# A change to a kernel

A Trainium2 kernel in Tile. Each change is traced through the code before it is run; then its result is given, and at the end why.

## The inputs

From the reference program:

~~~python
D_MODEL = 2048
BATCH = 1
SEQ = 256
DEPTH = 1
MEM_LEN = 256
HEAD_DIM = 128
H_HGRN = 6
H_FOX = 6
H_MEM = 4
W_HGRN = H_HGRN * HEAD_DIM
W_FOX = H_FOX * HEAD_DIM
W_MEM = H_MEM * HEAD_DIM
D_FF = 128 * ((8 * D_MODEL // 3 + 127) // 128)
CHUNK = 64
Q_BLOCK = 128
N_BRANCH = 3
EPS = 1e-6
IN_SIZES = (W_HGRN, W_HGRN, W_HGRN, W_HGRN,
            W_FOX, W_FOX, W_FOX, H_FOX,
            W_MEM)
IN_COLS = sum(IN_SIZES)
IN_SPLITS = tuple(int(s) for s in np.cumsum(IN_SIZES)[:-1])
kernel_name = "hybrid_hgrn2_fox_mem_macaron"
_drawn_inputs = setup_inputs
def setup_inputs(seed: int = 0) -> dict:
    key = jax.random.key(seed)
    ks = jax.random.split(key, 32)
    L = DEPTH
    def dense(k, fan_in, fan_out):
        return jax.random.normal(k, (L, fan_in, fan_out), jnp.float32) * fan_in ** -0.5
    def gain(k, n):
        return 1.0 + 0.05 * jax.random.normal(k, (L, n), jnp.float32)
    return {
        "x": jax.random.normal(ks[0], (BATCH, SEQ, D_MODEL), jnp.float32),
        "mem": jax.random.normal(ks[1], (BATCH, MEM_LEN, D_MODEL), jnp.float32),
        "ffn1_pre": gain(ks[2], D_MODEL),
        "ffn1_post": gain(ks[3], D_MODEL),
        "ffn1_wg": dense(ks[4], D_MODEL, D_FF),
        "ffn1_wu": dense(ks[5], D_MODEL, D_FF),
        "ffn1_wd": dense(ks[6], D_FF, D_MODEL),
        "mix_pre": gain(ks[7], D_MODEL),
        "mix_post": gain(ks[8], D_MODEL),
        "mem_norm": gain(ks[9], D_MODEL),
        "w_in": dense(ks[10], D_MODEL, IN_COLS),
        "hgrn_lb": 0.1 * jax.random.normal(ks[11], (DEPTH + 1, W_HGRN), jnp.float32),
        "hgrn_gnorm": gain(ks[12], W_HGRN),
        "fox_fb": 1.0 + 0.1 * jax.random.normal(ks[13], (L, H_FOX), jnp.float32),
        "w_mem_kv": dense(ks[14], D_MODEL, 2 * W_MEM),
        "w_hgrn_out": dense(ks[15], W_HGRN, D_MODEL),
        "w_fox_out": dense(ks[16], W_FOX, D_MODEL),
        "w_mem_out": dense(ks[17], W_MEM, D_MODEL),
        "w_gate": dense(ks[18], D_MODEL, N_BRANCH * D_MODEL),
        "w_o": dense(ks[19], D_MODEL, D_MODEL),
        "ffn2_pre": gain(ks[20], D_MODEL),
        "ffn2_post": gain(ks[21], D_MODEL),
        "ffn2_wg": dense(ks[22], D_MODEL, D_FF),
        "ffn2_wu": dense(ks[23], D_MODEL, D_FF),
        "ffn2_wd": dense(ks[24], D_FF, D_MODEL),
    }
def setup_inputs(seed=0):
    import zlib
    import numpy as np
    out = dict(_drawn_inputs(seed))
    spreads = {}
    factors = {'mem_norm': 8.0, 'hgrn_lb': 64.0, 'fox_fb': 192.768, 'ffn2_post': 3.498, 'hgrn_gnorm': 8.0}
    for name, (base, spread) in spreads.items():
        noise = np.random.default_rng([zlib.crc32(name.encode()), seed]).standard_normal(out[name].shape)
        drawn = base * np.exp(spread * noise) if base else spread * noise
        out[name] = __import__('jax').numpy.asarray(drawn.astype(out[name].dtype))
    for name, factor in factors.items():
        out[name] = (out[name] * factor).astype(out[name].dtype)
    return out
~~~

## The kernel

This version passes the check below.

~~~python
from contextlib import ExitStack
import numpy as np
import concourse.bass as bass
import concourse.tile as tile
from concourse import mybir
from concourse._compat import with_exitstack
F32 = mybir.dt.float32
F32R = mybir.dt.float32r
I32 = mybir.dt.int32
AF = mybir.ActivationFunctionType
ALU = mybir.AluOpType
AX = mybir.AxisListType
PSUM = bass.MemoryType.PSUM
P = 128
D = 2048
T = 256
KD = D // P
DFF = 5504
EPS = 1e-6
HD = 128
QS = float(HD) ** -0.5
W3 = 384
LEVELS = (1, 2, 4, 8, 16, 32, 64)
N_SLOT = 20
N_TMP = 7
N_RAW = 3
N_SPLIT = 6
N_ACC = 5
N_TP = 3
BIG = 6
def constants():
    ident = np.eye(P, dtype=np.float32)
    r = np.arange(P)
    causal = np.where(r[None, :] <= r[:, None], 0.0, -3.0e38).astype(np.float32)
    masks = np.zeros((P, len(LEVELS), 64), np.int32)
    for i, m in enumerate(LEVELS):
        node = np.arange(64) // m
        masks[:, i, :] = ((r[:, None] // (2 * m)) == node[None, :]) & ((r[:, None] % (2 * m)) < m)
    return {
        "c_ident": ident,
        "c_causal": causal,
        "c_masks": masks.reshape(P, len(LEVELS) * 64),
    }
@with_exitstack
def layer(ctx: ExitStack, tc: tile.TileContext, a, out: bass.AP):
    nc = tc.nc
    V, S, G, PE = nc.vector, nc.scalar, nc.gpsimd, nc.tensor
    const = ctx.enter_context(tc.tile_pool(name="const", bufs=1))
    pool = ctx.enter_context(tc.tile_pool(name="pool", bufs=2))
    psp = ctx.enter_context(tc.tile_pool(name="psp", bufs=1, space=PSUM))
    dram = ctx.enter_context(tc.tile_pool(name="dram", bufs=1, space=bass.MemoryType.DRAM))
    uid = [0]
    def nm(s):
        uid[0] += 1
        return f"{s}_{uid[0]}"
    def slot(shape, dt=F32, s="s"):
        return pool.tile(shape, dt, tag="slot", bufs=N_SLOT, name=nm(s))
    def tmp(shape, s="t"):
        return pool.tile(shape, F32, tag="tmp", bufs=N_TMP, name=nm(s))
    def small(shape, s="sm"):
        return pool.tile(shape, F32, tag="small", bufs=24, name=nm(s))
    def acc(w):
        return psp.tile([P, 512], F32, tag="acc", bufs=N_ACC, name=nm("acc"))[:, :w]
    def tp(*shape):
        n = int(np.prod(shape))
        t = psp.tile([P, 512], F32, tag="tp", bufs=N_TP, name=nm("tp"))[:, :n]
        if len(shape) == 2:
            t = t.rearrange("p (a b) -> p a b", b=shape[1])
        return t
    def f32(ap):
        return ap.bitcast(F32)
    ident = const.tile([P, P], F32, name="ident")
    S.dma_start(out=ident, in_=a["c_ident"])
    warm = const.tile([P, P], F32, name="warm")
    V.memset(warm, 0.0)
    at = {}
    def columns(rows, q):
        n_row = sum(n for _, n in rows)
        vrow = const.tile([n_row, P], F32, name=nm("vrow"))
        vec = const.tile([P, n_row], F32, name=nm("vec"))
        o = 0
        for name, n in rows:
            q.dma_start(out=vrow[o:o + n, :], in_=a[name].rearrange("l (r c) -> (l r) c", c=P))
            at[name] = (vec, o)
            o += n
        def turn():
            pv = tp(n_row)
            PE.transpose(pv, vrow, ident[:n_row, :n_row])
            V.tensor_copy(vec, pv)
        return turn
    turn_first = columns([("mem_norm", 16), ("ffn1_pre", 16)], S)
    turn_rest = columns([("mix_pre", 16), ("ffn2_pre", 16), ("hgrn_lb", 12), ("hgrn_gnorm", 6)], G)
    def col(name, i, n):
        vec, o = at[name]
        return vec[:, o + i:o + i + n]
    causal = const.tile([P, P], F32, name="causal")
    masks = const.tile([P, len(LEVELS), 64], I32, name="masks")
    fb = const.tile([6, 1], F32, name="fb")
    def rsqrt(ss, d, n=1, factor=1.0):
        v, s, r, b, q = (small([P, n]) for _ in range(5))
        V.tensor_scalar(v, ss, 1.0 / d, EPS, ALU.mult, ALU.add)
        S.activation(s, v, AF.Sqrt)
        V.reciprocal(r, s)
        if n == 1:
            V.tensor_scalar(b, r, r, v, ALU.mult, ALU.mult)
            V.tensor_scalar(b, b, -0.5, 1.5, ALU.mult, ALU.add)
            V.tensor_scalar(q, r, b, factor, ALU.mult, ALU.mult)
        else:
            V.tensor_tensor(b, r, r, ALU.mult)
            V.tensor_tensor(b, b, v, ALU.mult)
            V.tensor_scalar(b, b, -0.5, 1.5, ALU.mult, ALU.add)
            V.tensor_tensor(q, r, b, ALU.mult)
        return q
    def sumsq(src, dst):
        j = tmp([P, 512], "junk")
        S.activation(j[:, :src.shape[-1]], src, AF.Square, accum_out=dst)
    def split(hi, lo, src):
        S.activation(hi, src, AF.Copy)
        V.tensor_tensor(lo, src, f32(hi), ALU.subtract)
    def transposed(src, n):
        p = tp(n, P)
        for i in range(n):
            PE.transpose(p[:, i, :], src[:, i * P:(i + 1) * P], ident)
        return p
    def split_T(hi, lo, src, n, gain=None):
        p = transposed(src, n)
        if gain is None:
            split(hi, lo, p)
            return
        for i in range(n):
            g = gain[:, i:i + 1]
            S.activation(hi[:, i, :], p[:, i, :], AF.Copy, scale=g)
            V.scalar_tensor_tensor(lo[:, i, :], p[:, i, :], g, f32(hi[:, i, :]), ALU.mult, ALU.subtract)
    def linear(lhs, nk, chunks, evac, head=2, tail=4, by_chunk=None, before=None, kb=None):
        width = sum(w for _, _, w in chunks)
        kb = kb or max(1, 2048 // width)
        kh = max(1, 1024 // width)
        span = []
        for _, _, w in chunks:
            o = span[-1].stop if span else 0
            span.append(slice(o, o + w))
        parts = {}
        def load(k0, n):
            raw = pool.tile([P, 2048], F32, tag="raw", bufs=N_RAW, name=nm("raw"))[:, :n * width]
            raw = raw.rearrange("p (k c) -> p k c", c=width)
            off = 0
            runs = []
            for W, c, w in chunks:
                if runs and runs[-1][0] is W and runs[-1][1] + runs[-1][2] == c:
                    runs[-1][2] += w
                else:
                    runs.append([W, c, w])
            for W, c, w in runs:
                src = W[k0 * P:(k0 + n) * P, c:c + w].rearrange("(k p) c -> p k c", p=P)
                nc.sync.dma_start(out=raw[:, :, off:off + w], in_=src)
                off += w
            for j in range(0, n, kh):
                m = min(kh, n - j)
                hi = pool.tile([P, 1024], F32R, tag="whi", bufs=N_SPLIT, name=nm("whi"))[:, :m * width]
                lo = pool.tile([P, 1024], F32R, tag="wlo", bufs=N_SPLIT, name=nm("wlo"))[:, :m * width]
                hi = hi.rearrange("p (k c) -> p k c", c=width)
                lo = lo.rearrange("p (k c) -> p k c", c=width)
                split(hi, lo, raw[:, j:j + m, :])
                for i in range(m):
                    parts[k0 + j + i] = (hi[:, i, :], lo[:, i, :])
        batches = [min(head, nk)]
        while sum(batches) < nk:
            left = nk - sum(batches)
            batches.append(left if left <= tail else min(2, left - tail))
        loaded = 0
        ps = [None, None]
        k0 = 0
        for bi, nb in enumerate(batches):
            last = bi == len(batches) - 1
            if before is not None:
                before(k0)
            while loaded < k0 + nb:
                n = min(kb, nk - loaded)
                load(loaded, n)
                loaded += n
            for t in range(2):
                if bi == 0:
                    ps[t] = [acc(w) for _, _, w in chunks]
                whole = [list(range(len(chunks)))]
                for cs in ([[c] for c in whole[0]] if last and by_chunk else whole):
                    for k in range(k0, k0 + nb):
                        lh, ll = lhs(k, t)
                        wh, wl = parts[k]
                        for c in cs:
                            sl = span[c]
                            PE.matmul(ps[t][c], lh, wh[:, sl], start=(k == 0), stop=False)
                            PE.matmul(ps[t][c], lh, wl[:, sl], start=False, stop=False)
                        for c in cs:
                            PE.matmul(ps[t][c], ll, wh[:, span[c]], start=False, stop=(k == nk - 1))
                    if last and by_chunk:
                        by_chunk(t, cs[0], ps[t][cs[0]])
                if last:
                    evac(t, ps[t])
            k0 += nb
    def new_uT():
        r = []
        for t in range(2):
            h = pool.tile([P, KD, P], F32R, tag=f"uh{t}", bufs=1, name=nm("uh"))
            l = pool.tile([P, KD, P], F32R, tag=f"ul{t}", bufs=1, name=nm("ul"))
            r.append((h, l))
        return r
    def from_uT(u):
        return lambda k, t: (u[t][0][:, k, :], u[t][1][:, k, :])
    def gain_rows(g):
        t = [slot([P, 1024], F32, "gp") for _ in range(2)]
        for h in range(2):
            G.dma_start(out=t[h], in_=g[0, h * 1024:(h + 1) * 1024].partition_broadcast(P))
        return t
    def closer(y, gp, factor, resid, keep, gname, final):
        ss = [small([P, 4], "ss") for _ in range(2)]
        xr = [[slot([P, 1024], F32, "xr") for _ in range(2)] for _ in range(2)]
        for t in range(2):
            for h in range(2):
                G.dma_start(out=xr[t][h], in_=resid[t * P:(t + 1) * P, h * 1024:(h + 1) * 1024])
        u = new_uT() if final is None else None
        rstd = {}
        def part(tiles, t, c):
            return tiles[t][c // 2][:, (c % 2) * 512:(c % 2) * 512 + 512]
        def chunk(t, c, ps, partial):
            yc = part(y, t, c)
            gc = gp[c // 2][:, (c % 2) * 512:(c % 2) * 512 + 512]
            sc = ss[t][:, c:c + 1]
            if partial:
                V.tensor_tensor(yc, ps, yc, ALU.add)
                sumsq(yc, sc)
                V.tensor_tensor(yc, yc, gc, ALU.mult)
            else:
                sumsq(ps, sc)
                V.tensor_tensor(yc, ps, gc, ALU.mult)
        def post(t):
            s1 = small([P, 1])
            V.tensor_reduce(s1, ss[t], AX.X, ALU.add)
            r = rsqrt(s1, D, 1, factor)
            s2 = small([P, 4], "ss2")
            for c in range(4):
                yc = part(y, t, c)
                V.scalar_tensor_tensor(yc, yc, r, part(xr, t, c), ALU.mult, ALU.add)
                rows, cols = slice(t * P, (t + 1) * P), slice(c * 512, (c + 1) * 512)
                if final is not None:
                    nc.sync.dma_start(out=final[rows, cols], in_=yc)
                    continue
                ks = slice(4 * c, 4 * c + 4)
                split_T(u[t][0][:, ks, :], u[t][1][:, ks, :], yc, 4, col(gname, 4 * c, 4))
                sumsq(yc, s2[:, c:c + 1])
                G.dma_start(out=keep[rows, cols], in_=yc)
            if final is None:
                s3 = small([P, 1])
                V.tensor_reduce(s3, s2, AX.X, ALU.add)
                rstd[t] = rsqrt(s3, D)
        return chunk, post, u, rstd
    PARTS = [(0, 15), (15, 29), (29, 43)]
    def ffn(u, r, wg, wu, wd, gpost, resid, keep, gname, final):
        y = None
        for pi, (f0, f1) in enumerate(PARTS):
            hT = {}
            for f in range(f0, f1, 4):
                n = min(4, f1 - f)
                w = n * P
                hh = slot([P, 4, 2, P], F32R, "hh")
                hl = slot([P, 4, 2, P], F32R, "hl")
                for i in range(n):
                    hT[f + i] = (hh[:, i], hl[:, i])
                def evac(t, ps, hh=hh, hl=hl, n=n, w=w):
                    sg = tmp([P, 512], "sg")[:, :w]
                    S.activation(sg, ps[0], AF.Silu, scale=r(t))
                    h = tmp([P, 512], "h")[:, :w]
                    V.scalar_tensor_tensor(h, ps[1], r(t), sg, ALU.mult, ALU.mult)
                    split_T(hh[:, :n, t, :], hl[:, :n, t, :], h, n)
                linear(from_uT(u), KD, [(wg, f * P, w), (wu, f * P, w)], evac, head=BIG if f == 0 else 2)
            if y is None:
                y = [[slot([P, 1024], F32, "y") for _ in range(2)] for _ in range(2)]
            last = pi == len(PARTS) - 1
            if last:
                chunk, post, un, rn = closer(y, gain_rows(gpost), 0.5, resid, keep, gname, final)
            for half in range(2):
                def by_chunk(t, i, ps, half=half):
                    c = 2 * half + i
                    yc = y[t][half][:, i * 512:(i + 1) * 512]
                    if last:
                        chunk(t, c, ps, True)
                    elif pi == 0:
                        S.activation(yc, ps, AF.Copy)
                    else:
                        V.tensor_tensor(yc, ps, yc, ALU.add)
                def evac2(t, ps, half=half):
                    if last and half == 1:
                        post(t)
                closing = last and half == 1
                linear(lambda k, t: (hT[f0 + k][0][:, t, :], hT[f0 + k][1][:, t, :]), f1 - f0,
                       [(wd[f0 * P:f1 * P], half * 1024, 512), (wd[f0 * P:f1 * P], half * 1024 + 512, 512)], evac2,
                       tail=BIG if closing else 4, by_chunk=by_chunk)
        return un, rn
    W = {k: a[k][0] for k in ("ffn1_wg", "ffn1_wu", "ffn1_wd", "w_in", "w_mem_kv", "w_hgrn_out", "w_fox_out",
                              "w_mem_out", "w_gate", "w_o", "ffn2_wg", "ffn2_wu", "ffn2_wd")}
    x_in = a["x"][0]
    mem_in = a["mem"][0]
    x1 = dram.tile([T, D], F32, name="x1")
    x2 = dram.tile([T, D], F32, name="x2")
    cbuf = dram.tile([6, T], F32, name="cbuf")
    def prepare(src, c, t, gname, hi, lo, s2):
        xc = tmp([P, 512], "x0")
        nc.sync.dma_start(out=xc, in_=src[t * P:(t + 1) * P, c * 512:(c + 1) * 512])
        split_T(hi, lo, xc, 4, col(gname, 4 * c, 4))
        sumsq(xc, s2[:, c:c + 1])
    def pre_rstd(s2):
        s3 = small([P, 1])
        V.tensor_reduce(s3, s2, AX.X, ALU.add)
        r = pool.tile([P, 1], F32, tag="rstd", bufs=16, name=nm("rstd"))
        V.tensor_copy(r, rsqrt(s3, D))
        return r
    mT = [(slot([P, 4, 2, P], F32R, "mh"), slot([P, 4, 2, P], F32R, "ml")) for _ in range(4)]
    s_mem = [small([P, 4], "ss2") for _ in range(2)]
    s_x = [small([P, 4], "ss2") for _ in range(2)]
    rmem, r0 = {}, {}
    u0 = new_uT()
    mkT = slot([P, 4, T], F32, "mkT")
    mv = slot([P, 2, 512], F32, "mv")
    wp = tp(P)
    for _ in range(9):
        PE.matmul(wp, warm, warm, start=True, stop=True)
    turn_first()
    def before_kv(k):
        if k % 4 == 0:
            c = k // 4
            for t in range(2):
                prepare(mem_in, c, t, "mem_norm", mT[c][0][:, :, t, :], mT[c][1][:, :, t, :], s_mem[t])
                if c == 3:
                    rmem[t] = pre_rstd(s_mem[t])
        elif k in (6, 10):
            t = (k - 6) // 4
            for c in range(4):
                ks = slice(4 * c, 4 * c + 4)
                prepare(x_in, c, t, "ffn1_pre", u0[t][0][:, ks, :], u0[t][1][:, ks, :], s_x[t])
            r0[t] = pre_rstd(s_x[t])
    def evac_kv(t, ps):
        k = tmp([P, 512], "mk")
        S.activation(k, ps[0], AF.Copy, scale=rmem[t])
        S.activation(mv[:, t, :], ps[1], AF.Copy, scale=rmem[t])
        p = transposed(k, 4)
        V.tensor_copy(mkT[:, :, t * P:(t + 1) * P], p)
    linear(lambda k, t: (mT[k // 4][0][:, k % 4, t, :], mT[k // 4][1][:, k % 4, t, :]), KD,
           [(W["w_mem_kv"], 0, 512), (W["w_mem_kv"], 512, 512)], evac_kv, before=before_kv, kb=1)
    turn_rest()
    u1, st1 = ffn(u0, lambda t: r0[t], W["ffn1_wg"], W["ffn1_wu"], W["ffn1_wd"], a["ffn1_post"], x_in, x1,
                  "mix_pre", None)
    rm = []
    for t in range(2):
        r = pool.tile([P, 2], F32, tag="rstd", bufs=16, name=nm("rstd"))
        V.tensor_copy(r[:, 0:1], st1[t])
        V.tensor_scalar(r[:, 1:2], st1[t], QS, None, ALU.mult)
        rm.append(r)
    def rx(t):
        return rm[t][:, 0:1]
    G.dma_start(out=causal, in_=a["c_causal"])
    G.dma_start(out=masks, in_=a["c_masks"].rearrange("p (l c) -> p l c", c=64))
    G.dma_start(out=fb, in_=a["fox_fb"].rearrange("l h -> h l"))
    lb = const.tile([P, 6], F32, name="lb")
    oml = const.tile([P, 6], F32, name="oml")
    l0, l1 = col("hgrn_lb", 0, 6), col("hgrn_lb", 6, 6)
    mx, e0, e1 = small([P, 6]), small([P, 6]), small([P, 6])
    V.tensor_tensor(mx, l0, l1, ALU.max)
    V.tensor_tensor(e0, l0, mx, ALU.subtract)
    V.tensor_tensor(e1, l1, mx, ALU.subtract)
    S.activation(e0, e0, AF.Exp)
    S.activation(e1, e1, AF.Exp)
    V.tensor_tensor(e1, e1, e0, ALU.add)
    V.reciprocal(e1, e1)
    V.tensor_tensor(lb, e0, e1, ALU.mult)
    V.tensor_scalar(oml, lb, -1.0, 1.0, ALU.mult, ALU.add)
    w_in = W["w_in"]
    lu = from_uT(u1)
    oT = {}
    def proj(chunks, evac, head=2):
        linear(lu, KD, [(w_in, c, w) for c, w in chunks], evac, head=head)
    mqT = slot([P, 4, T], F32, "mqT")
    def evac_mq(t, ps):
        q = tmp([P, 512], "mq")
        S.activation(q, ps[0], AF.Copy, scale=rx(t))
        p = transposed(q, 4)
        V.tensor_copy(mqT[:, :, t * P:(t + 1) * P], p)
    proj([(5382, 512)], evac_mq, head=12)
    om = slot([P, 2, 512], F32, "om")
    for h in range(4):
        sc = tp(2, T)
        for t in range(2):
            PE.matmul(sc[:, t, :], mqT[:, h, t * P:(t + 1) * P], mkT[:, h, :], start=True, stop=True)
        m2 = small([P, 2])
        V.tensor_reduce(m2, sc, AX.X, ALU.max)
        V.tensor_scalar(m2, m2, -QS, None, ALU.mult)
        rs = small([P, 2])
        p = tmp([P, 2, T], "mp")
        for t in range(2):
            S.activation(p[:, t, :], sc[:, t, :], AF.Exp, bias=m2[:, t:t + 1], scale=QS, accum_out=rs[:, t:t + 1])
        pt = transposed(p.rearrange("p t m -> p (t m)"), 4)
        pT = tmp([P, 4, P], "mpT")
        V.tensor_copy(pT, pt)
        ov = tp(2, P)
        for t in range(2):
            for m in range(2):
                PE.matmul(ov[:, t, :], pT[:, 2 * t + m, :], mv[:, m, h * P:(h + 1) * P], start=(m == 0), stop=(m == 1))
        V.reciprocal(rs, rs)
        V.tensor_tensor(om[:, :, h * P:(h + 1) * P], ov, rs.unsqueeze(2).broadcast_to([P, 2, P]), ALU.mult)
    omh, oml_ = slot([P, 4, 2, P], F32R, "omh"), slot([P, 4, 2, P], F32R, "oml")
    for t in range(2):
        split_T(omh[:, :, t, :], oml_[:, :, t, :], om[:, t, :], 4)
    for i in range(4):
        oT["mem", i] = (omh[:, i], oml_[:, i])
    def hgrn(half):
        c0 = half * W3
        h0 = 3 * half
        q = slot([P, 3, T], F32, "hq")
        g = slot([P, 3, T], F32, "hg")
        k = slot([P, 3, T], F32, "hk")
        sf = slot([P, 3, T], F32, "hS")
        v = slot([P, 2, W3], F32, "hv")
        og = slot([P, 2, W3], F32, "hog")
        def silu(dst, ps, t):
            s = tmp([P, 512], "sig")[:, :W3]
            S.activation(s, ps, AF.Sigmoid, scale=rx(t))
            V.scalar_tensor_tensor(dst, ps, rx(t), s, ALU.mult, ALU.mult)
        def evac_qf(t, ps):
            ts = slice(t * P, (t + 1) * P)
            qt = tmp([P, 512], "qt")[:, :W3]
            silu(qt, ps[0], t)
            ft = tmp([P, 512], "ft")[:, :W3]
            S.activation(ft, ps[1], AF.Sigmoid, scale=rx(t))
            p = transposed(qt, 3)
            S.activation(q[:, :, ts], p, AF.Copy)
            p = transposed(ft, 3)
            for i in range(3):
                V.tensor_scalar(g[:, i, ts], p[:, i, :], oml[:, h0 + i:h0 + i + 1], lb[:, h0 + i:h0 + i + 1],
                                ALU.mult, ALU.add)
        def evac_vo(t, ps):
            S.activation(v[:, t, :], ps[0], AF.Copy, scale=rx(t))
            silu(og[:, t, :], ps[1], t)
        proj([(c0, W3), (768 + c0, W3)], evac_qf)
        proj([(1536 + c0, W3), (2304 + c0, W3)], evac_vo)
        V.tensor_scalar(k, g, -1.0, 1.0, ALU.mult, ALU.add)
        V.memset(sf, 1.0)
        A = slot([P, 3, 2, P], F32, "hA")
        for j in range(2):
            js = slice(j * P, (j + 1) * P)
            dg = tp(3, P)
            for i in range(3):
                PE.matmul(dg[:, i, :], k[:, i, js], q[:, i, js], start=True, stop=True)
            V.tensor_tensor(A[:, :, j, :], dg, ident.unsqueeze(1).broadcast_to([P, 3, P]), ALU.mult)
        Aoff = tmp([P, 3, P], "Aoff")
        for li, m in enumerate((*LEVELS, P)):
            nb = P // m
            gv = g.rearrange("p h (n r) -> p (h n) r", r=2 * m)
            sv = sf.rearrange("p h (n r) -> p (h n) r", r=2 * m)
            qv = q.rearrange("p h (n r) -> p (h n) r", r=2 * m)
            Q = tmp([P, 3, P], "hQ")
            V.tensor_tensor(Q.rearrange("p h (n r) -> p (h n) r", r=m), qv[:, :, m:], gv[:, :, m:], ALU.mult)
            if m == 1:
                K = k
            else:
                K = slot([P, 3, T], F32, "hK")
                if m < P:
                    V.tensor_tensor(K, k, sf, ALU.mult)
                else:
                    V.tensor_tensor(K[:, :, :P], k[:, :, :P], sf[:, :, :P], ALU.mult)
            if m == P:
                of = tp(3, P)
                for i in range(3):
                    PE.matmul(of[:, i, :], K[:, i, :P], Q[:, i, :], start=True, stop=True)
                V.tensor_copy(Aoff, of)
                break
            L = tp(6, 64)
            for i in range(3):
                for j in range(2):
                    PE.matmul(L[:, 2 * i + j, :], K[:, i, j * P:(j + 1) * P], Q[:, i, j * 64:(j + 1) * 64],
                              start=True, stop=True)
            Av = A.rearrange("p h j (n r) -> p (h j) n r", r=2 * m)[:, :, :, m:]
            Lv = L.rearrange("p b (n r) -> p b n r", r=m)
            Mv = masks[:, li, :].rearrange("p (n r) -> p n r", r=m).unsqueeze(1).broadcast_to([P, 6, 64 // m, m])
            V.copy_predicated(Av, Mv, Lv)
            shape = [P, 3 * nb, m]
            V.tensor_tensor(sv[:, :, :m], sv[:, :, :m], gv[:, :, 2 * m - 1:].broadcast_to(shape), ALU.mult)
            V.tensor_tensor(gv[:, :, m:], gv[:, :, m:], gv[:, :, m - 1:m].broadcast_to(shape), ALU.mult)
        oh, ol = slot([P, 3, 2, P], F32R, "ohh"), slot([P, 3, 2, P], F32R, "ohl")
        for t in range(2):
            op = tp(3, P)
            for i in range(3):
                vs = slice(i * P, (i + 1) * P)
                if t == 0:
                    PE.matmul(op[:, i, :], A[:, i, 0, :], v[:, 0, vs], start=True, stop=True)
                else:
                    PE.matmul(op[:, i, :], Aoff[:, i, :], v[:, 0, vs], start=True, stop=False)
                    PE.matmul(op[:, i, :], A[:, i, 1, :], v[:, 1, vs], start=False, stop=True)
            sq = tmp([P, 3, P], "osq")
            S.activation(sq, op, AF.Square)
            s3 = small([P, 3])
            V.tensor_reduce(s3, sq, AX.X, ALU.add)
            r3 = rsqrt(s3, HD, 3)
            on = tmp([P, 3, P], "on")
            V.tensor_tensor(on, op, r3.unsqueeze(2).broadcast_to([P, 3, P]), ALU.mult)
            on = on.rearrange("p h c -> p (h c)")
            V.tensor_tensor(on, on, og[:, t, :], ALU.mult)
            split_T(oh[:, :, t, :], ol[:, :, t, :], on, 3, col("hgrn_gnorm", h0, 3))
        for i in range(3):
            oT["hgrn", h0 + i] = (oh[:, i], ol[:, i])
    hgrn(0)
    hgrn(1)
    fv = [slot([P, 2, W3], F32, "fv") for _ in range(2)]
    fx = slot([P, 4, T], F32, "fx")[:6]
    fy = slot([P, 4, T], F32, "fy")[:6]
    zT, ones6 = fy[:, 0], fy[:, 1]
    V.memset(ones6, 1.0)
    def evac_fv(t, ps):
        S.activation(fv[0][:, t, :], ps[0], AF.Copy, scale=rx(t))
        S.activation(fv[1][:, t, :], ps[1][:, :W3], AF.Copy, scale=rx(t))
        z = small([P, 6], "ff")
        V.tensor_scalar(z, ps[1][:, W3:], rx(t), None, ALU.mult)
        p = tp(P)
        PE.transpose(p[:6, :], z, ident)
        V.tensor_scalar(zT[:, t * P:(t + 1) * P], p[:6, :], fb, None, ALU.add)
    proj([(4608, W3), (4992, W3 + 6)], evac_fv)
    w1, w2, w3, w4 = (fx[:, i] for i in range(4))
    cc = fy[:, 2]
    V.scalar_tensor_tensor(w1, zT, -1.0, zT, ALU.mult, ALU.max)
    S.activation(w1, w1, AF.Exp, scale=-1.0)
    V.tensor_scalar(w2, w1, 1.0, None, ALU.add)
    S.activation(w3, w2, AF.Ln)
    V.tensor_scalar(w4, w2, -1.0, None, ALU.add)
    V.tensor_tensor(w4, w1, w4, ALU.subtract)
    V.reciprocal(w2, w2)
    V.tensor_tensor(w4, w4, w2, ALU.mult)
    V.tensor_tensor(w3, w3, w4, ALU.add)
    V.scalar_tensor_tensor(w3, zT, 0.0, w3, ALU.min, ALU.subtract)
    V.tensor_tensor_scan(cc, ones6, w3, 0.0, ALU.mult, ALU.add)
    cT = const.tile([P, 2, 6], F32, name="cT")
    for t in range(2):
        p = tp(6)
        PE.transpose(p, cc[:, t * P:(t + 1) * P], ident[:6, :6])
        V.tensor_copy(cT[:, t, :], p)
    V.tensor_scalar(w1, cc, -1.0, None, ALU.mult)
    G.dma_start(out=cbuf, in_=w1)
    def fox(half):
        c0 = half * W3
        h0 = 3 * half
        qT = slot([P, 3, T], F32, "fqT")
        kT = slot([P, 3, T], F32, "fkT")
        def evac_qk(t, ps):
            for dst, p, r in ((qT, ps[0], rm[t][:, 1:2]), (kT, ps[1], rx(t))):
                s = tmp([P, 512], "fqk")[:, :W3]
                S.activation(s, p, AF.Copy, scale=r)
                p3 = transposed(s, 3)
                V.tensor_copy(dst[:, :, t * P:(t + 1) * P], p3)
        proj([(3072 + c0, W3), (3840 + c0, W3)], evac_qk)
        of = slot([P, 2, W3], F32, "of")
        for i in range(3):
            h = h0 + i
            B = tmp([P, 3, P], "B")
            G.dma_start(out=B[:, 0, :], in_=cbuf[h, 0:P].partition_broadcast(P))
            G.dma_start(out=B[:, 1:3, :], in_=cbuf[h, :].rearrange("(b c) -> b c", c=P).partition_broadcast(P))
            Bd = B[:, ::2, :]
            V.tensor_tensor(Bd, Bd, causal.unsqueeze(1).broadcast_to([P, 2, P]), ALU.add)
            sc = tp(3, P)
            sc = sc.rearrange("p a b -> p (a b)")
            B = B.rearrange("p a b -> p (a b)")
            PE.matmul(sc[:, :P], qT[:, i, :P], kT[:, i, :P], start=True, stop=True)
            PE.matmul(sc[:, P:], qT[:, i, P:], kT[:, i, :], start=True, stop=True)
            sm = tmp([P, W3], "fs")
            nmx, rs = small([P, 2]), small([P, 2])
            for t, sl in ((0, slice(0, P)), (1, slice(P, W3))):
                V.scalar_tensor_tensor(sm[:, sl], sc[:, sl], cT[:, t, h:h + 1], B[:, sl], ALU.add, ALU.add)
                V.tensor_reduce(nmx[:, t:t + 1], sm[:, sl], AX.X, ALU.max, negate=True)
                S.activation(sm[:, sl], sm[:, sl], AF.Exp, bias=nmx[:, t:t + 1], accum_out=rs[:, t:t + 1])
            pt = transposed(sm, 3)
            pT = tmp([P, 3, P], "fpT")
            V.tensor_copy(pT, pt)
            ov = tp(2, P)
            vs = slice(i * P, (i + 1) * P)
            PE.matmul(ov[:, 0, :], pT[:, 0, :], fv[half][:, 0, vs], start=True, stop=True)
            PE.matmul(ov[:, 1, :], pT[:, 1, :], fv[half][:, 0, vs], start=True, stop=False)
            PE.matmul(ov[:, 1, :], pT[:, 2, :], fv[half][:, 1, vs], start=False, stop=True)
            V.reciprocal(rs, rs)
            V.tensor_tensor(of[:, :, vs], ov, rs.unsqueeze(2).broadcast_to([P, 2, P]), ALU.mult)
        fh, fl = slot([P, 3, 2, P], F32R, "ofh"), slot([P, 3, 2, P], F32R, "ofl")
        for t in range(2):
            split_T(fh[:, :, t, :], fl[:, :, t, :], of[:, t, :], 3)
        for i in range(3):
            oT["fox", h0 + i] = (fh[:, i], fl[:, i])
    fox(0)
    fox(1)
    branches = [("mem", 2, 4, W["w_mem_out"]), ("hgrn", 0, 6, W["w_hgrn_out"]), ("fox", 1, 6, W["w_fox_out"])]
    eT = {}
    for half in range(2):
        merged = []
        gates = {}
        def gate(b):
            gt = [slot([P, 1024], F32, "gate") for _ in range(2)]
            gates[b] = gt
            def evac(t, ps):
                for i in range(2):
                    S.activation(gt[t][:, i * 512:(i + 1) * 512], ps[i], AF.Sigmoid, scale=rx(t))
            c = b * D + half * 1024
            linear(lu, KD, [(W["w_gate"], c, 512), (W["w_gate"], c + 512, 512)], evac)
        def branch(n, name, b, nk, w):
            if n == 0:
                merged.extend(slot([P, 1024], F32, "merged") for _ in range(2))
            if n == 2:
                for t in range(2):
                    eT[half, t] = (slot([P, 8, P], F32R, "eh"), slot([P, 8, P], F32R, "el"))
            def evac(t, ps):
                for i in range(2):
                    sl = slice(i * 512, (i + 1) * 512)
                    mc = merged[t][:, sl]
                    if n == 0:
                        V.tensor_tensor(mc, ps[i], gates[b][t][:, sl], ALU.mult)
                    else:
                        x = tmp([P, 512], "gm")
                        V.tensor_tensor(x, ps[i], gates[b][t][:, sl], ALU.mult)
                        V.tensor_tensor(mc, mc, x, ALU.add)
                    if n == 2:
                        h, l = eT[half, t]
                        split_T(h[:, 4 * i:4 * i + 4, :], l[:, 4 * i:4 * i + 4, :], mc, 4)
            linear(lambda k, t: (oT[name, k][0][:, t, :], oT[name, k][1][:, t, :]), nk,
                   [(w, half * 1024, 512), (w, half * 1024 + 512, 512)], evac)
        if half == 0:
            for name, b, nk, w in branches:
                gate(b)
            for n, (name, b, nk, w) in enumerate(branches):
                branch(n, name, b, nk, w)
        else:
            for n, (name, b, nk, w) in enumerate(branches):
                gate(b)
                branch(n, name, b, nk, w)
    y = [[slot([P, 1024], F32, "ym") for _ in range(2)] for _ in range(2)]
    chunk, post, u2, st2 = closer(y, gain_rows(a["mix_post"]), 1.0, x1, x2, "ffn2_pre", None)
    for half in range(2):
        def evac_o(t, ps, half=half):
            if half == 1:
                post(t)
        linear(lambda k, t: (eT[k // 8, t][0][:, k % 8, :], eT[k // 8, t][1][:, k % 8, :]), KD,
               [(W["w_o"], half * 1024, 512), (W["w_o"], half * 1024 + 512, 512)], evac_o,
               tail=BIG if half else 4, by_chunk=lambda t, i, ps, half=half: chunk(t, 2 * half + i, ps, False))
    r2 = []
    for t in range(2):
        r = pool.tile([P, 1], F32, tag="rstd", bufs=16, name=nm("rstd"))
        V.tensor_copy(r, st2[t])
        r2.append(r)
    ffn(u2, lambda t: r2[t], W["ffn2_wg"], W["ffn2_wu"], W["ffn2_wd"], a["ffn2_post"], x2, None, None, out)
_INS = ["x", "mem", "ffn1_pre", "ffn1_post", "ffn1_wg", "ffn1_wu", "ffn1_wd", "mix_pre", "mix_post", "mem_norm", "w_in",
        "hgrn_lb", "hgrn_gnorm", "fox_fb", "w_mem_kv", "w_hgrn_out", "w_fox_out", "w_mem_out", "w_gate", "w_o",
        "ffn2_pre", "ffn2_post", "ffn2_wg", "ffn2_wu", "ffn2_wd"]
def kernel(**inputs):
    import concourse.bacc as _bacc
    from concourse.bass_utils import run_bass_kernel_spmd as _run
    nc = _bacc.Bacc("TRN2", target_bir_lowering=False, num_devices=1)
    arrays, aps = {}, {}
    given = {n: np.ascontiguousarray(inputs[n]) for n in _INS}
    given.update(constants())
    for name, v in given.items():
        arrays[f"in_{name}_dram"] = v
        aps[name] = nc.dram_tensor(f"in_{name}_dram", v.shape, mybir.dt.from_np(v.dtype), kind="ExternalInput").ap()
    out = nc.dram_tensor("out_0_dram", (1, T, D), F32, kind="ExternalOutput").ap()
    with tile.TileContext(nc) as tc:
        layer(tc, aps, out[0])
    r = _run(nc, [arrays], core_ids=[0])
    return r.results[0]["out_0_dram"]
~~~

## The check

Each version is built for the chip and then run in the instruction-level simulator with its race detector on. The run must end, and the outputs must be finite and agree with the reference within bounds. A version can fail by a data race, a semaphore race, a deadlock, NaN or inf, wrong values, a read of memory that it has not written, or a refusal by the build. The simulator fills memory that was never written with NaN and refuses most reads of bytes that still belong to an earlier tile. Tile gives a tile its slot at its first write; tiles of one tag take their slots in the order in which the code first writes them, while other ready work may be reordered; a deadlock over slots is found when the kernel is built.

## Change 1, to the kernel above

~~~diff
--- before.py
+++ after.py
@@ -21,7 +21,7 @@
 QS = float(HD) ** -0.5
 W3 = 384
 LEVELS = (1, 2, 4, 8, 16, 32, 64)
-N_SLOT = 20
+N_SLOT = 21
 N_TMP = 7
 N_RAW = 3
 N_SPLIT = 6
@@ -71,7 +71,7 @@
         return ap.bitcast(F32)
     ident = const.tile([P, P], F32, name="ident")
     S.dma_start(out=ident, in_=a["c_ident"])
-    warm = const.tile([P, P], F32, name="warm")
+    warm = tmp([P, P], "warm")
     V.memset(warm, 0.0)
     at = {}
     def columns(rows, q):
@@ -88,18 +88,22 @@
             PE.transpose(pv, vrow, ident[:n_row, :n_row])
             V.tensor_copy(vec, pv)
         return turn
-    turn_first = columns([("mem_norm", 16), ("ffn1_pre", 16)], S)
-    turn_rest = columns([("mix_pre", 16), ("ffn2_pre", 16), ("hgrn_lb", 12), ("hgrn_gnorm", 6)], G)
+    turn_first = columns([("ffn1_pre", 16)], S)
+    turn_rest = columns([("mem_norm", 16), ("mix_pre", 16), ("ffn2_pre", 16), ("hgrn_lb", 12), ("hgrn_gnorm", 6)], G)
     def col(name, i, n):
         vec, o = at[name]
         return vec[:, o + i:o + i + n]
     causal = const.tile([P, P], F32, name="causal")
     masks = const.tile([P, len(LEVELS), 64], I32, name="masks")
     fb = const.tile([6, 1], F32, name="fb")
-    def rsqrt(ss, d, n=1, factor=1.0):
+    def rsqrt(ss, d, n=1, factor=1.0, rest=None):
         v, s, r, b, q = (small([P, n]) for _ in range(5))
-        V.tensor_scalar(v, ss, 1.0 / d, EPS, ALU.mult, ALU.add)
-        S.activation(s, v, AF.Sqrt)
+        if rest is None:
+            V.tensor_scalar(v, ss, 1.0 / d, EPS, ALU.mult, ALU.add)
+            S.activation(s, v, AF.Sqrt)
+        else:
+            S.activation(s, ss, AF.Sqrt, bias=rest, scale=1.0 / d)
+            V.tensor_scalar(v, ss, 1.0 / d, rest, ALU.mult, ALU.add)
         V.reciprocal(r, s)
         if n == 1:
             V.tensor_scalar(b, r, r, v, ALU.mult, ALU.mult)
@@ -211,12 +215,15 @@
         for h in range(2):
             G.dma_start(out=t[h], in_=g[0, h * 1024:(h + 1) * 1024].partition_broadcast(P))
         return t
-    def closer(y, gp, factor, resid, keep, gname, final):
+    def closer(y, gp, factor, resid, keep, gname, final, ahead):
         ss = [small([P, 4], "ss") for _ in range(2)]
-        xr = [[slot([P, 1024], F32, "xr") for _ in range(2)] for _ in range(2)]
-        for t in range(2):
-            for h in range(2):
-                G.dma_start(out=xr[t][h], in_=resid[t * P:(t + 1) * P, h * 1024:(h + 1) * 1024])
+        rest = [small([P, 1], "rest") for _ in range(2)]
+        xr = None
+        if ahead:
+            xr = [[slot([P, 1024], F32, "xr") for _ in range(2)] for _ in range(2)]
+            for t in range(2):
+                for h in range(2):
+                    G.dma_start(out=xr[t][h], in_=resid[t * P:(t + 1) * P, h * 1024:(h + 1) * 1024])
         u = new_uT() if final is None else None
         rstd = {}
         def part(tiles, t, c):
@@ -232,15 +239,27 @@
             else:
                 sumsq(ps, sc)
                 V.tensor_tensor(yc, ps, gc, ALU.mult)
+            if c == 2:
+                V.tensor_reduce(rest[t], ss[t][:, :3], AX.X, ALU.add)
+                V.tensor_scalar(rest[t], rest[t], 1.0 / D, EPS, ALU.mult, ALU.add)
+                j = small([P, 1])
+                S.activation(j, rest[t], AF.Sqrt)
         def post(t):
-            s1 = small([P, 1])
-            V.tensor_reduce(s1, ss[t], AX.X, ALU.add)
-            r = rsqrt(s1, D, 1, factor)
+            r = rsqrt(ss[t][:, 3:4], D, 1, factor, rest[t])
             s2 = small([P, 4], "ss2")
             for c in range(4):
                 yc = part(y, t, c)
-                V.scalar_tensor_tensor(yc, yc, r, part(xr, t, c), ALU.mult, ALU.add)
                 rows, cols = slice(t * P, (t + 1) * P), slice(c * 512, (c + 1) * 512)
+                if ahead:
+                    xc = part(xr, t, c)
+                else:
+                    xc = tmp([P, 512], "xr")
+                    G.dma_start(out=xc, in_=resid[rows, cols])
+                if final is not None and c == 3:
+                    S.activation(yc, yc, AF.Copy, scale=r)
+                    G.tensor_tensor(yc, yc, xc, ALU.add)
+                else:
+                    V.scalar_tensor_tensor(yc, yc, r, xc, ALU.mult, ALU.add)
                 if final is not None:
                     nc.sync.dma_start(out=final[rows, cols], in_=yc)
                     continue
@@ -253,8 +272,8 @@
                 V.tensor_reduce(s3, s2, AX.X, ALU.add)
                 rstd[t] = rsqrt(s3, D)
         return chunk, post, u, rstd
-    PARTS = [(0, 15), (15, 29), (29, 43)]
-    def ffn(u, r, wg, wu, wd, gpost, resid, keep, gname, final):
+    PARTS = [(0, 16), (16, 32), (32, 43)]
+    def ffn(u, r, wg, wu, wd, gpost, resid, keep, gname, final, ahead, before_first=None, before_close=None):
         y = None
         for pi, (f0, f1) in enumerate(PARTS):
             hT = {}
@@ -271,12 +290,14 @@
                     h = tmp([P, 512], "h")[:, :w]
                     V.scalar_tensor_tensor(h, ps[1], r(t), sg, ALU.mult, ALU.mult)
                     split_T(hh[:, :n, t, :], hl[:, :n, t, :], h, n)
-                linear(from_uT(u), KD, [(wg, f * P, w), (wu, f * P, w)], evac, head=BIG if f == 0 else 2)
+                linear(from_uT(u), KD, [(wg, f * P, w), (wu, f * P, w)], evac,
+                       head=BIG if f == 0 and not before_first else 2, before=before_first if f == 0 else None,
+                       kb=1 if f == 0 and before_first else None)
             if y is None:
                 y = [[slot([P, 1024], F32, "y") for _ in range(2)] for _ in range(2)]
             last = pi == len(PARTS) - 1
             if last:
-                chunk, post, un, rn = closer(y, gain_rows(gpost), 0.5, resid, keep, gname, final)
+                chunk, post, un, rn = closer(y, gain_rows(gpost), 0.5, resid, keep, gname, final, ahead)
             for half in range(2):
                 def by_chunk(t, i, ps, half=half):
                     c = 2 * half + i
@@ -293,7 +314,8 @@
                 closing = last and half == 1
                 linear(lambda k, t: (hT[f0 + k][0][:, t, :], hT[f0 + k][1][:, t, :]), f1 - f0,
                        [(wd[f0 * P:f1 * P], half * 1024, 512), (wd[f0 * P:f1 * P], half * 1024 + 512, 512)], evac2,
-                       tail=BIG if closing else 4, by_chunk=by_chunk)
+                       tail=BIG if closing and ahead else 4, by_chunk=by_chunk,
+                       before=before_close if closing else None)
         return un, rn
     W = {k: a[k][0] for k in ("ffn1_wg", "ffn1_wu", "ffn1_wd", "w_in", "w_mem_kv", "w_hgrn_out", "w_fox_out",
                               "w_mem_out", "w_gate", "w_o", "ffn2_wg", "ffn2_wu", "ffn2_wd")}
@@ -313,30 +335,40 @@
         r = pool.tile([P, 1], F32, tag="rstd", bufs=16, name=nm("rstd"))
         V.tensor_copy(r, rsqrt(s3, D))
         return r
-    mT = [(slot([P, 4, 2, P], F32R, "mh"), slot([P, 4, 2, P], F32R, "ml")) for _ in range(4)]
-    s_mem = [small([P, 4], "ss2") for _ in range(2)]
     s_x = [small([P, 4], "ss2") for _ in range(2)]
-    rmem, r0 = {}, {}
+    r0 = {}
     u0 = new_uT()
-    mkT = slot([P, 4, T], F32, "mkT")
-    mv = slot([P, 2, 512], F32, "mv")
     wp = tp(P)
     for _ in range(9):
         PE.matmul(wp, warm, warm, start=True, stop=True)
-    turn_first()
-    def before_kv(k):
+    def before_first(k):
         if k % 4 == 0:
             c = k // 4
+            ks = slice(4 * c, 4 * c + 4)
+            for t in range(2):
+                prepare(x_in, c, t, "ffn1_pre", u0[t][0][:, ks, :], u0[t][1][:, ks, :], s_x[t])
+                if c == 0 and t == 0:
+                    turn_first()
+                if c == 3:
+                    r0[t] = pre_rstd(s_x[t])
+    mT = []
+    s_mem = []
+    rmem = {}
+    def before_close(k):
+        if not mT:
+            turn_rest()
+            mT.extend((slot([P, 4, 2, P], F32R, "mh"), slot([P, 4, 2, P], F32R, "ml")) for _ in range(4))
+            s_mem.extend(small([P, 4], "ss2") for _ in range(2))
+        if k % 2 == 0 and k < 8:
+            c = k // 2
             for t in range(2):
                 prepare(mem_in, c, t, "mem_norm", mT[c][0][:, :, t, :], mT[c][1][:, :, t, :], s_mem[t])
                 if c == 3:
                     rmem[t] = pre_rstd(s_mem[t])
-        elif k in (6, 10):
-            t = (k - 6) // 4
-            for c in range(4):
-                ks = slice(4 * c, 4 * c + 4)
-                prepare(x_in, c, t, "ffn1_pre", u0[t][0][:, ks, :], u0[t][1][:, ks, :], s_x[t])
-            r0[t] = pre_rstd(s_x[t])
+    u1, st1 = ffn(u0, lambda t: r0[t], W["ffn1_wg"], W["ffn1_wu"], W["ffn1_wd"], a["ffn1_post"], x_in, x1,
+                  "mix_pre", None, False, before_first, before_close)
+    mkT = slot([P, 4, T], F32, "mkT")
+    mv = slot([P, 2, 512], F32, "mv")
     def evac_kv(t, ps):
         k = tmp([P, 512], "mk")
         S.activation(k, ps[0], AF.Copy, scale=rmem[t])
@@ -344,10 +376,7 @@
         p = transposed(k, 4)
         V.tensor_copy(mkT[:, :, t * P:(t + 1) * P], p)
     linear(lambda k, t: (mT[k // 4][0][:, k % 4, t, :], mT[k // 4][1][:, k % 4, t, :]), KD,
-           [(W["w_mem_kv"], 0, 512), (W["w_mem_kv"], 512, 512)], evac_kv, before=before_kv, kb=1)
-    turn_rest()
-    u1, st1 = ffn(u0, lambda t: r0[t], W["ffn1_wg"], W["ffn1_wu"], W["ffn1_wd"], a["ffn1_post"], x_in, x1,
-                  "mix_pre", None)
+           [(W["w_mem_kv"], 0, 512), (W["w_mem_kv"], 512, 512)], evac_kv)
     rm = []
     for t in range(2):
         r = pool.tile([P, 2], F32, tag="rstd", bufs=16, name=nm("rstd"))
@@ -383,7 +412,7 @@
         S.activation(q, ps[0], AF.Copy, scale=rx(t))
         p = transposed(q, 4)
         V.tensor_copy(mqT[:, :, t * P:(t + 1) * P], p)
-    proj([(5382, 512)], evac_mq, head=12)
+    proj([(5382, 512)], evac_mq)
     om = slot([P, 2, 512], F32, "om")
     for h in range(4):
         sc = tp(2, T)
@@ -633,7 +662,7 @@
                 gate(b)
                 branch(n, name, b, nk, w)
     y = [[slot([P, 1024], F32, "ym") for _ in range(2)] for _ in range(2)]
-    chunk, post, u2, st2 = closer(y, gain_rows(a["mix_post"]), 1.0, x1, x2, "ffn2_pre", None)
+    chunk, post, u2, st2 = closer(y, gain_rows(a["mix_post"]), 1.0, x1, x2, "ffn2_pre", None, True)
     for half in range(2):
         def evac_o(t, ps, half=half):
             if half == 1:
@@ -646,7 +675,7 @@
         r = pool.tile([P, 1], F32, tag="rstd", bufs=16, name=nm("rstd"))
         V.tensor_copy(r, st2[t])
         r2.append(r)
-    ffn(u2, lambda t: r2[t], W["ffn2_wg"], W["ffn2_wu"], W["ffn2_wd"], a["ffn2_post"], x2, None, None, out)
+    ffn(u2, lambda t: r2[t], W["ffn2_wg"], W["ffn2_wu"], W["ffn2_wd"], a["ffn2_post"], x2, None, None, out, True)
 _INS = ["x", "mem", "ffn1_pre", "ffn1_post", "ffn1_wg", "ffn1_wu", "ffn1_wd", "mix_pre", "mix_post", "mem_norm", "w_in",
         "hgrn_lb", "hgrn_gnorm", "fox_fb", "w_mem_kv", "w_hgrn_out", "w_fox_out", "w_mem_out", "w_gate", "w_o",
         "ffn2_pre", "ffn2_post", "ffn2_wg", "ffn2_wu", "ffn2_wd"]
~~~

### Trace

1. The hunks, in order.
 - `N_SLOT` 20 to 21: tag "slot", tiles of up to 4 KiB per partition.
 - `warm` moves from the const pool to tag "tmp".
 - `turn_first` now covers only `ffn1_pre` (16 rows). `turn_rest` covers 16+16+16+12+6 = 66 rows, with `mem_norm` at offset 0.
 - `rsqrt` gains `rest`, used as an ACT bias and a pointer scalar.
 - `closer` gains `ahead`. Tiles `xr` are optional, and `rest` comes from tag "small".
 - `chunk` at c == 2 writes `rest[t]` and a spare `j`.
 - `post` reads `ss[t][:, 3:4]`, takes `xc` from "slot" or "tmp", and closes the final chunk with `G.tensor_tensor`.
 - `PARTS` becomes 16, 16, 11. `ffn` gains two hooks and changes its heads, tails and `kb`.
 - The memory preparation moves into the closing linear of the first ffn, and the input preparation into its first linear. `mkT`, `mv` and the kv linear follow that ffn.
 - `proj` for `mq` loses `head=12`. The call sites gain `ahead`.

2. `warm`: `V.memset(warm, 0.0)` is its first write and nine matmuls read it. After them the tmp slot is free, and 512 bytes per partition fit the tag's 2 KiB tile. This closes at the last `PE.matmul(wp, warm, warm, ...)`.

3. `turn_rest`: `vrow` is [66, 128] and `pv = tp(66)` is 264 bytes of a 2 KiB bank. `PE.transpose(pv, vrow, ident[:66, :66])` has matching shapes. It now runs at the first `before_close`. Its earliest readers are `col("mem_norm", ...)` in the `prepare` just below it, then `col("mix_pre", ...)` in `post`, then `col("hgrn_lb", ...)`. All are traced after `turn_rest()`, so `V.tensor_copy(vec, pv)` precedes them. Closed.

4. `turn_first`: who writes the `vec` that holds `ffn1_pre`, and is it written before its first read?
 - `columns` only allocates `vec` and loads `vrow`. The sole writer of `vec` is `V.tensor_copy(vec, pv)` inside `turn()`.
 - The old code called `turn_first()` straight after the warm-up matmuls, before any `prepare`. That call is deleted.
 - The new call sits in `before_first`. By hand, `linear` for f = 0 has bi = 0 and k0 = 0, so `before(k0)` runs with k = 0. Then c = 0 and `ks = slice(0, 4)`.
 - At t = 0 the first statement is `prepare(x_in, c, t, "ffn1_pre", ...)`. It loads `xc` and calls `split_T(hi, lo, xc, 4, col(gname, 4 * c, 4))`.
 - There `gain` is `vec[:, 0:4]`. For i = 0, `S.activation(hi[:, i, :], p[:, i, :], AF.Copy, scale=g)` reads `vec[:, 0:1]`, and `V.scalar_tensor_tensor(lo[:, i, :], ..., g, ...)` reads it again. The same happens for i = 1, 2 and 3.
 - Only after `prepare` returns does `if c == 0 and t == 0: turn_first()` trace the write.

5. Could something rescue that order? Dependencies follow the traced accesses, so a read traced before a write makes the write wait for the read (WAR). It does not make the read wait for the write. `col` returns a slice of the tile, not a deferred value, and no other line writes this `vec`: the `vec` of `turn_rest` is a separate tile. The t = 0, c = 0 readers therefore have no producer, and the tile has no first write to give it a slot before them. At t = 1, c = 0 and at every later trip the write has been traced, so only the first eight scale reads are exposed. This is a read of never written memory on every schedule.

6. Schedule of the first linear: nk = 16, head 2, tail 4 give batches 2,2,2,2,2,2,4 and k0 = 0,2,4,6,8,10,12. The condition `k % 4 == 0` fires at 0, 4, 8 and 12, giving c = 0 to 3. Chunk c covers k = 4c to 4c+3, ahead of the matmuls that use it. `r0[t]` is set at k0 = 12, and `evac` calls `r(t)` only in that last batch. Apart from step 4 this part closes.

7. Schedule of the closing linear: nk = 43 − 32 = 11 and tail = 4, because `ahead` is False. Batches are 2,2,2,1,4 with k0 = 0,2,4,6,7. `k % 2 == 0 and k < 8` fires at 0, 2, 4 and 6, so c = 0 to 3. All four `mT` pairs are filled and `rmem` is set before the kv linear.

8. Slots at that point: part three holds three groups of two tiles (6), `y` 4, gain rows 2 and `mT` 8, which is 20 of 21. In part two, the old 8 plus the new 8 plus `y` 4 is also 20. The second ffn's close needs 6 + 4 + 2 + 4 = 16. `mkT` and `mv` come after `y` and the gain rows can go. No cycle is seen.

9. `rsqrt` with `rest`: `chunk` at c = 2 runs after c = 0 and 1 for that t, since half 0 precedes half 1. `ss[t][:, :3]` is therefore written before the reduce. The variance is ss3/D + (ss0+ss1+ss2)/D + EPS, equal to the old form. ACT accepts a [128,1] bias with an immediate scale. The Trainium skill's VectorE page allows immediates and [P, 1] scalars. `j` is written and never read. Values close.

10. `post` with `ahead` False: each `xc` is filled by `G.dma_start` before `V.scalar_tensor_tensor` reads it. In tag "tmp" the first writes run xc0, junk0, xc1, junk1, and each is released within its own chunk, so seven buffers are enough. `G.tensor_tensor(yc, yc, xc, ALU.add)` has only SBUF operands, so the Trainium skill's PSUM rule against GpSimd does not bite. Its output waits on the ACT copy through `yc`.

11. Small tiles: `ss`, `rest`, `s_mem` and `ss2` make eight long-lived tiles in the first close, plus `rsqrt`'s five, well inside 24. `st1[t]` stays live across the kv linear, which takes no small tiles. Closed.

12. Weighing: the slots, hooks and arithmetic hold, and one fault is left. The gain column for `ffn1_pre` is read in the very first `prepare`, while its only write is traced afterwards. This lies near the start of the kernel and no schedule avoids it. The natural first report is a read of memory that was never written. NaN spreading from the unfilled bytes, or a build refusal because the tile has no slot, would be other faces of the same fault.

Verdict before the run: it reads memory that it has not written, or goes out of bounds (chance of passing: 4 in 100).

### Result

The version read memory that it had not written, or went out of bounds.

~~~text
RuntimeError: Attempt to read data for sbuf tensor vec_3_71 (id: 9) accessed memory that's uninitialized
~~~

## Trying a fix

Steps 4 and 5 found this fault. `vec_3` is the third name that `nm` counts, after `warm_1` and `vrow_2`, so it is the `ffn1_pre` column. The repair must trace `turn_first()` ahead of the first `prepare`, keeping it within `before_first`.

~~~diff
--- before.py
+++ after.py
@@ -347,7 +347,7 @@
             ks = slice(4 * c, 4 * c + 4)
             for t in range(2):
-                prepare(x_in, c, t, "ffn1_pre", u0[t][0][:, ks, :], u0[t][1][:, ks, :], s_x[t])
                 if c == 0 and t == 0:
                     turn_first()
+                prepare(x_in, c, t, "ffn1_pre", u0[t][0][:, ks, :], u0[t][1][:, ks, :], s_x[t])
                 if c == 3:
                     r0[t] = pre_rstd(s_x[t])
~~~

`V.tensor_copy(vec, pv)` is now traced before every scale read, so those reads wait for it. `pv` still takes one of three `tp` banks and is released by that copy, so no space total changes. The other column tile is already turned before its readers. What remains is a second fault hidden behind the early stop, in the moved memory preparation or the closing of the first ffn; the slot and batch counts there hold, so a pass is likely. Chance of passing: 88 in 100.

The patched version passed the check.

The run confirms that the patch cures the fault in the check; the patched version was not run on a chip. It moves one call and leaves every other line of the change as it was. By tag order the `tp` tile `pv` is now also first written ahead of the `tp` tile of the first `prepare`, which the gain reads alone do not need. "The repair must trace" the call ahead of the first read of the gain column is true, but "ahead of the first `prepare`" and "keeping it within `before_first`" are choices: any earlier place after `columns` has returned `turn_first` would do. The moved preparation and `rest` passed only together, so neither is proven alone.

## Why change 1 failed

The rule that decides the case comes from the code and the message: dependencies follow traced order, so a write traced later cannot feed an earlier read; it can only be made to wait for it.

Before the change, the lines were protected by the direct `turn_first()` after the warm-up matmuls, ahead of the `linear` whose hook `before_kv` calls `prepare`.

A run on a chip would be harmed too (none was made): whatever bytes lie in `vec` would scale the first four column blocks of `u0[0]`.

The trace in hindsight. Steps 4 and 5 decided it and hold: step 4 by following the first trip statement by statement, step 5 by ruling out a rescue. The eight exposed reads, the 66 rows, the two batch lists and the 20 of 21 slots agree with the code on a recount.

The result settles step 12's open doubt: the build did not refuse for want of a slot, and the check stopped at the read itself, before any report of NaN. No second fault showed in the run of the patched version, which keeps the hooks, slots and `rest` arithmetic that steps 6 to 11 closed.

To carry over. When a deferred setup call is moved, for instance into a loop body or a hook, check that it is traced before the first read of the tile it fills, including reads made through a helper such as `col` in the very first trip.
